# A change to a kernel

A Trainium2 kernel in Tile for eight cores. Each change is traced through the code before it is run; then its result is given, and at the end why.

## The inputs

From the reference program:

~~~python
D_MODEL = 2048
BATCH = 1
SEQ = 512
DEPTH = 2
N_REC = (DEPTH + 1) // 2
N_ATT = DEPTH // 2
RG_WIDTH = 2048
RG_HEADS = 8
RG_BLOCK = RG_WIDTH // RG_HEADS
CONV_WIDTH = 4
RG_C = 8.0
HG_HEADS = 16
HG_DK = 128
HG_DV = 128
HG_QK = HG_HEADS * HG_DK
HG_WIDTH = HG_HEADS * HG_DV
HG_CHUNK = 64
REC_IN = 2 * RG_WIDTH + 2 * HG_QK + 2 * HG_WIDTH
REC_OUT = RG_WIDTH + HG_WIDTH
REC_SPLITS = (RG_WIDTH, 2 * RG_WIDTH, 2 * RG_WIDTH + HG_QK,
              2 * RG_WIDTH + 2 * HG_QK, 2 * RG_WIDTH + 2 * HG_QK + HG_WIDTH)
ATT_HEADS = 8
ATT_DH = 128
ATT_QK = ATT_HEADS * 2 * ATT_DH
ATT_WIDTH = ATT_HEADS * 2 * ATT_DH
ATT_IN = 2 * ATT_QK + 2 * ATT_WIDTH
ATT_SPLITS = (ATT_QK, 2 * ATT_QK, 2 * ATT_QK + ATT_WIDTH)
ATT_BLOCK = 128
ROPE_DIM = ATT_DH // 4
ROPE_THETA = 500000.0
NORM_EPS = 1e-6
SUBLN_EPS = 1e-5
kernel_name = 'hybrid_rglru_hgrn2_diffattn'
_drawn_inputs = setup_float32
def setup_float32(seed: int = 0) -> dict:
    key = jax.random.key(0)
    ks = jax.random.split(key, 24)
    f32 = jnp.float32
    def nrm(k, shape, scale):
        return jax.random.normal(k, shape, f32) * scale
    u = jax.random.uniform(ks[10], (N_REC, RG_WIDTH), f32, 0.9, 0.999)
    a0 = u ** (1.0 / RG_C)
    rg_lambda = jnp.log(a0) - jnp.log1p(-a0)
    return {
        'x': nrm(ks[0], (BATCH, SEQ, D_MODEL), 1.0),
        'rec_norm': 1.0 + nrm(ks[1], (N_REC, D_MODEL), 0.01),
        'rec_w_in': nrm(ks[2], (N_REC, D_MODEL, REC_IN), D_MODEL ** -0.5),
        'rg_conv_w': nrm(ks[3], (N_REC, CONV_WIDTH, RG_WIDTH), CONV_WIDTH ** -0.5),
        'rg_conv_b': nrm(ks[4], (N_REC, RG_WIDTH), 0.01),
        'rg_w_gate_a': nrm(ks[5], (N_REC, RG_HEADS, RG_BLOCK, RG_BLOCK), RG_BLOCK ** -0.5),
        'rg_b_gate_a': nrm(ks[6], (N_REC, RG_WIDTH), 0.01),
        'rg_w_gate_x': nrm(ks[7], (N_REC, RG_HEADS, RG_BLOCK, RG_BLOCK), RG_BLOCK ** -0.5),
        'rg_b_gate_x': nrm(ks[8], (N_REC, RG_WIDTH), 0.01),
        'rg_lambda': rg_lambda,
        'hg_lb': nrm(ks[11], (N_REC, HG_QK), 0.5),
        'hg_out_norm': 1.0 + nrm(ks[12], (N_REC, HG_DV), 0.01),
        'rec_w_out': nrm(ks[13], (N_REC, REC_OUT, D_MODEL), REC_OUT ** -0.5),
        'att_norm': 1.0 + nrm(ks[14], (N_ATT, D_MODEL), 0.01),
        'att_w_in': nrm(ks[15], (N_ATT, D_MODEL, ATT_IN), D_MODEL ** -0.5),
        'att_q_norm': 1.0 + nrm(ks[16], (N_ATT, ATT_DH), 0.01),
        'att_k_norm': 1.0 + nrm(ks[17], (N_ATT, ATT_DH), 0.01),
        'att_lambda': nrm(ks[18], (N_ATT, 4, ATT_DH), 0.1),
        'att_sub_norm': 1.0 + nrm(ks[19], (N_ATT, 2 * ATT_DH), 0.01),
        'att_w_out': nrm(ks[20], (N_ATT, ATT_WIDTH, D_MODEL), ATT_WIDTH ** -0.5),
    }
def setup_float32(seed=0):
    import zlib
    import numpy as np
    out = dict(_drawn_inputs(seed))
    spreads = {}
    factors = {'rec_norm': 7.506,
     'rg_b_gate_a': 8.0,
     'rg_b_gate_x': 8.0,
     'hg_out_norm': 8.0,
     'att_norm': 8.0,
     'att_q_norm': 8.0,
     'att_k_norm': 8.0,
     'att_lambda': 2.699,
     'att_sub_norm': 8.0}
    for name, (base, spread) in spreads.items():
        noise = np.random.default_rng([zlib.crc32(name.encode()), seed]).standard_normal(out[name].shape)
        drawn = base * np.exp(spread * noise) if base else spread * noise
        out[name] = __import__('jax').numpy.asarray(drawn.astype(out[name].dtype))
    for name, factor in factors.items():
        out[name] = (out[name] * factor).astype(out[name].dtype)
    return out
def setup_inputs():
    return {k: jnp.asarray(v).astype(jnp.bfloat16) for k, v in setup_float32(0).items()}
~~~

## The kernel

This version passes the check below.

~~~python
import math
import numpy as np
import concourse.bass as bass
from concourse import mybir
AF = mybir.ActivationFunctionType
OP = mybir.AluOpType
AX = mybir.AxisListType
BF = mybir.dt.bfloat16
F16 = mybir.dt.float16
F32 = mybir.dt.float32
U8 = mybir.dt.uint8
T = 512
D = 2048
GROUPS = [list(range(8))]
LAM_INIT = 0.8 - 0.6 * math.exp(-0.3)
HSCALE = 1.0 / 16.0
XSC = 64.0
def input_shard_spec():
    ax = ("core_a", "core_b", "hbm")
    return {
        "x": (None, ax, None),
        "rg_conv_w": (None, None, ax),
        "rg_conv_b": (None, ax),
        "rg_w_gate_a": (None, ax, None, None),
        "rg_b_gate_a": (None, ax),
        "rg_w_gate_x": (None, ax, None, None),
        "rg_b_gate_x": (None, ax),
        "rg_lambda": (None, ax),
        "rec_w_out": (None, None, ax),
        "att_norm": (None, ax),
        "att_w_out": (None, None, ax),
    }
def _level_masks():
    s = np.arange(32)[:, None]
    t = np.arange(32)[None, :]
    ms = [s == t]
    h = 1
    while h <= 16:
        ms.append((s // (2 * h) == t // (2 * h)) & ((s // h) % 2 == 0) & ((t // h) % 2 == 1))
        h *= 2
    out = np.zeros((128, 6, 8, 32), np.uint8)
    for i, m in enumerate(ms):
        out[:, i, :, :] = np.tile(m.astype(np.uint8), (4, 1))[:, None, :]
    return out.reshape(128, 6 * 256)
def _rope_tables():
    half = 16
    inv = 500000.0 ** (-np.arange(0, 32, 2, dtype=np.float64) / 32)
    ang = np.arange(T, dtype=np.float64)[:, None] * inv
    cos, sin = np.cos(ang), np.sin(ang)
    cc = np.concatenate([cos, cos], 1)
    ss = np.concatenate([-sin, sin], 1)
    tab = np.stack([cc, ss], 1)
    tab = tab.reshape(4, 128, 2, 32).transpose(1, 0, 2, 3)
    return np.ascontiguousarray(tab).astype(np.float32).reshape(128, 256)
def kernel(tc, ins, outs):
    import contextlib
    import ml_dtypes
    nc = tc.nc
    V, S, G, PE, SY = nc.vector, nc.scalar, nc.gpsimd, nc.tensor, nc.sync
    out = outs[0]
    x = ins["x"]
    ET = mybir.EngineType
    bf = ml_dtypes.bfloat16
    maskb = np.where(np.arange(128)[None, :] <= np.arange(128)[:, None], 0.0, -1e30).astype(np.float32)
    c_maskb = nc.inline_tensor(maskb.astype(bf), name="c_maskb")
    c_lvl = nc.inline_tensor(_level_masks(), name="c_lvl")
    c_rope = nc.inline_tensor(_rope_tables(), name="c_rope")
    with contextlib.ExitStack() as es:
        cst = es.enter_context(tc.tile_pool(name="cst", bufs=1))
        wp = es.enter_context(tc.tile_pool(name="wp", bufs=1))
        psA = es.enter_context(tc.tile_pool(name="psA", bufs=4, space=bass.MemoryType.PSUM))
        psB = es.enter_context(tc.tile_pool(name="psB", bufs=4, space=bass.MemoryType.PSUM))
        l0 = es.enter_context(contextlib.ExitStack())
        w0 = l0.enter_context(tc.tile_pool(name="w0", bufs=1))
        def mm_ps():
            return psA.tile([128, 512], F32, name="mm", tag="mm")
        def aux_ps(dt=F32, n=512):
            return psB.tile([128, n], dt, name="aux", tag="aux")
        wz = cst.tile([128, 512], BF, name="wz")
        V.memset(wz[:], 0.0)
        ident = cst.tile([128, 128], BF, name="ident")
        prow = cst.tile([48, 128], BF, name="prow")
        lamrow = cst.tile([2, 128], BF, name="lamrow")
        xs = w0.tile([64, D], BF, name="xs", tag="s4", bufs=6)
        pida = S.partition_id()
        SY.dma_start(out=xs[:, 0:512], in_=x[0, :, 0:512])
        SY.dma_start(out=prow[0:16, :], in_=ins["rec_norm"][0, :].rearrange("(k p) -> k p", p=128))
        SY.dma_start(out=xs[:, 512:D], in_=x[0, :, 512:D])
        ones_bf = cst.tile([128, 128], BF, name="ones_bf")
        V.memset(ones_bf[:], 1.0)
        G.affine_select(out=ident[:], in_=ones_bf[:], pattern=[[-1, 128]], compare_op=OP.is_equal, fill=0.0, base=0, channel_multiplier=1)
        pid = SY.partition_id()
        w_in = ins["rec_w_in"]
        gw = {}
        def wload(name, gi, halves=1, w_t=None):
            if w_t is None:
                w_t = wp.tile([128, 16, 256], BF, name=f"w_{name}", tag="w8", bufs=6)
            v = w_in[0, :, bass.ds(pid * 256 + gi * 2048, 256)].rearrange("(k p) c -> p k c", p=128)
            n = 16 // halves
            for i in range(halves):
                SY.dma_start(out=w_t[:, i * n:(i + 1) * n, :], in_=v[:, i * n:(i + 1) * n, :])
            gw[name] = w_t
        w_f = wp.tile([128, 16, 256], BF, name="w_f", tag="w8", bufs=6)
        wf_v = w_in[0, :, bass.ds(pid * 256 + 3 * 2048, 256)].rearrange("(k p) c -> p k c", p=128)
        gw["f"] = w_f
        def wf_piece(i):
            SY.dma_start(out=w_f[:, 4 * i:4 * i + 4, :], in_=wf_v[:, 4 * i:4 * i + 4, :])
        S.dma_start(out=w_f[:, 0:4, :], in_=w_in[0, :, bass.ds(pida * 256 + 3 * 2048, 256)].rearrange("(k p) c -> p k c", p=128)[:, 0:4, :])
        S.dma_start(out=lamrow[:], in_=ins["rg_lambda"][0, :].rearrange("(m p) -> m p", p=128))
        def vec_rows(r0, ap, n):
            SY.dma_start(out=prow[r0:r0 + n, :], in_=ap)
        def load_rows():
            vec_rows(16, ins["rg_conv_w"][0, :, :].rearrange("t (m p) -> (t m) p", p=128), 8)
            vec_rows(24, ins["rg_conv_b"][0, :].rearrange("(m p) -> m p", p=128), 2)
            vec_rows(26, ins["rg_b_gate_a"][0, :].rearrange("(m p) -> m p", p=128), 2)
            vec_rows(28, ins["rg_b_gate_x"][0, :].rearrange("(m p) -> m p", p=128), 2)
            vec_rows(30, ins["hg_out_norm"][0:1, :], 1)
            vec_rows(31, ins["att_norm"][0, :].rearrange("(m p) -> m p", p=128), 2)
        NR = 33
        w_at = ins["att_w_in"]
        w_q = wp.tile([128, 16, 256], BF, name="w_q", tag="w8", bufs=6)
        wq_v = w_in[0, :, bass.ds(pid * 256 + 2 * 2048, 256)].rearrange("(k p) c -> p k c", p=128)
        identh = cst.tile([128, 128], F16, name="identh")
        V.tensor_copy(identh[:], ident[:])
        nhalf = cst.tile([128, 4], F32, name="nhalf")
        G.memset(nhalf[:], -0.5)
        def const_col(v, name):
            t_ = cst.tile([128, 1], F32, name=name)
            V.memset(t_[:], v)
            return t_
        c_tiny = const_col(1e-18, "c_tiny")
        c_one = const_col(1.0, "c_one")
        c_hgeps = const_col(128e-6, "c_hgeps")
        man = contextlib.ExitStack()
        man.enter_context(tc.manual_schedule(engines={ET.PE, ET.Activation, ET.Pool, ET.DVE, ET.SP}))
        def warm(n, w=512):
            for _ in range(n):
                wps = mm_ps()
                PE.matmul(wps[:, 0:w], lhsT=wz[:, 0:128], rhs=wz[:, 0:w], start=True, stop=True)
        class Coll:
            def __init__(self, dsts, **kw):
                self.st = contextlib.ExitStack()
                self.cc = self.st.enter_context(tc.collective(replica_groups=GROUPS, shared_outs=list(dsts), sems=len(dsts), **kw))
                self.dsts = list(dsts)
                self.i = 0
            def send(self, src, pat="R p f -> S p R f", i=None):
                i = self.i if i is None else i
                d, s = self.dsts[i], self.cc.sems[i]
                if pat is None:
                    inc = self.cc.remote_dma_broadcast_einops(d, src, remote_sem=s, rearrange="R p (S f) -> S p R f")
                else:
                    inc = self.cc.remote_dma_broadcast_einops(d, src, remote_sem=s, repeat=pat)
                self.cc.wait_inc(s, inc, acquire=[d])
                self.i += 1
            def close(self):
                self.st.close()
        hTq = [wp.tile([128, 4096], F16, name=f"hT{i}", tag="h8", bufs=2) for i in range(2)]
        hTd = [w0.tile([128, 8, 512], F16, name=f"hTd{i}") for i in range(2)]
        xo = w0.tile([64, 8, 256], BF, name="xo", tag="s4", bufs=6)
        rsb = w0.tile([128, 8, 64], F16, name="rsb")
        XC = [(0, 2), (2, 4), (4, 8), (8, 12), (12, 14), (14, 16)]
        NXC = len(XC)
        def hTc(c):
            k0, k1 = XC[c]
            return hTq[k0 // 8][:, (k0 % 8) * 512:((k1 - 1) % 8 + 1) * 512].rearrange("p (r k t) -> p r k t", r=8, t=64)
        cx = Coll([hTc(c).rearrange("p r k t -> p r (k t)") for c in range(NXC)] + [rsb[:], xo[:]])
        def hT(k):
            for c, (k0, k1) in enumerate(XC):
                if k0 <= k < k1:
                    return hTc(c)[:, :, k - k0, :]
        warm(4)
        warm(2, 128)
        grec = cst.tile([128, 16], F32, name="grec")
        ss = cst.tile([64, 2], F32, name="ss")
        rstd = cst.tile([64, 1], F32, name="rstd")
        sq1 = w0.tile([64, 1024], BF, name="sq1", tag="mx", bufs=3)
        sq2 = w0.tile([64, 1024], BF, name="sq2", tag="mx", bufs=3)
        hs = w0.tile([128, 16, 64], F16, name="hs")
        tps = []
        def xT(c):
            k0, k1 = XC[c]
            tp = aux_ps(F32, 256)
            for k in range(k0, k1):
                PE.matmul(tp[:, (k - k0) * 64:(k - k0) * 64 + 64], lhsT=xs[:, k * 128:(k + 1) * 128], rhs=ident[0:64, 0:64], start=True, stop=True)
            tps.append(tp)
        def xsend(c):
            k0, k1 = XC[c]
            n = k1 - k0
            V.tensor_tensor(hs[:, k0:k1, :], tps[c][:, 0:n * 64].rearrange("p (q t) -> p q t", q=n), grec[:, k0:k1].unsqueeze(2).to_broadcast([128, n, 64]), OP.mult)
            cx.send(hs[:, k0:k1, :].rearrange("p k t -> p (k t)"))
        def wf_gate(i, k):
            S.activation(w_f[0:1, 4 * i, 0:1], hs[0:1, k, 0:1], AF.Copy)
            wf_piece(i)
        xT(0)
        xT(1)
        p_ps = aux_ps(BF, 128)
        PE.transpose(p_ps[:, 0:16], prow[0:16, :], ident[0:16, 0:16])
        V.tensor_scalar(grec[:], p_ps[:, 0:16], 1.0 / XSC, None, OP.mult)
        warm(2)
        xsend(0)
        xsend(1)
        wf_gate(1, 1)
        wf_piece(2)
        for c in range(2, NXC):
            xT(c)
            xsend(c)
            if c == 2:
                S.activation(sq1[:], xs[:, 0:1024], AF.Square, accum_out=ss[:, 0:1])
                wf_gate(3, 7)
        S.activation(sq2[:], xs[:, 1024:2048], AF.Square, accum_out=ss[:, 1:2])
        splr = cst.tile([2, 128], BF, name="splr")
        S.activation(splr[:], lamrow[:], AF.Softplus, scale=-1.0)
        warm(2)
        ms = cst.tile([64, 1], F32, name="ms")
        V.tensor_tensor(ms[:], ss[:, 0:1], ss[:, 1:2], OP.add)
        V.tensor_scalar(ms[:], ms[:], 1.0 / D, 1e-6, OP.mult, OP.add)
        G.tensor_tensor(rstd[:], ms[:], nhalf[0:64, 0:1], OP.pow)
        dg = cst.tile([64, 64], F16, name="dg")
        V.tensor_scalar(dg[:], ident[0:64, 0:64], rstd[:], XSC, OP.mult, OP.mult)
        rsl = cst.tile([128, 64], F16, name="rsl")
        def proj_cm(name, m, mid=None):
            ps = mm_ps()
            for k in range(16):
                if k == 8 and mid is not None:
                    mid()
                if name in ("f", "q"):
                    PE.matmul(ps[:].rearrange("p (r t) -> p r t", r=8), lhsT=gw[name][:, k, m * 128:(m + 1) * 128], rhs=hT(k), start=(k == 0), stop=(k == 15))
                else:
                    PE.matmul(ps[:], lhsT=gw[name][:, k, m * 128:(m + 1) * 128], rhs=hTd[k // 8][:, k % 8, :], start=(k == 0), stop=(k == 15))
            return ps
        def big(name, dt=F32):
            return w0.tile([128, 1024], dt, name=name, tag="s4", bufs=6)
        def half(m):
            return slice(m * 512, (m + 1) * 512)
        f_ps = [mm_ps() for _ in range(2)]
        for c, (k0, k1) in enumerate(XC):
            for m in range(2):
                for k in range(k0, k1):
                    PE.matmul(f_ps[m][:].rearrange("p (r t) -> p r t", r=8), lhsT=gw["f"][:, k, m * 128:(m + 1) * 128], rhs=hT(k), start=(k == 0), stop=(k == 15))
            if c == 1:
                rp = aux_ps(F32, 64)
                PE.matmul(rp[:, 0:64], lhsT=ones_bf[0:64, :], rhs=dg[:], start=True, stop=True)
                V.tensor_copy(rsl[:], rp[:, 0:64])
                cx.send(rsl[:])
                S.activation(w_q[0:1, 0, 0:1], rsl[0:1, 0:1], AF.Copy)
        Sall = w0.tile([128, 2, 2688], F16, name="Sall")
        G.memset(Sall[:], 0.0)
        for i in range(4):
            SY.dma_start(out=w_q[:, 4 * i:4 * i + 4, :], in_=wq_v[:, 4 * i:4 * i + 4, :])
        gw["q"] = w_q
        lvlm = cst.tile([128, 6, 256], U8, name="lvlm")
        load_rows()
        SY.dma_start(out=lvlm[:], in_=c_lvl[:, :].rearrange("p (a b) -> p a b", a=6))
        wload("x", 0)
        wga = cst.tile([128, 2, 256], BF, name="wga")
        wgx = cst.tile([128, 2, 256], BF, name="wgx")
        SY.dma_start(out=wga[:], in_=ins["rg_w_gate_a"][0, 0, :, :].rearrange("(k p) c -> p k c", p=128))
        SY.dma_start(out=wgx[:], in_=ins["rg_w_gate_x"][0, 0, :, :].rearrange("(k p) c -> p k c", p=128))
        wload("rg", 1)
        wload("hg", 5)
        wload("v", 4)
        wo = wp.tile([128, 32, 256], BF, name="wo")
        SY.dma_start(out=wo[:, 0:16, :], in_=ins["rec_w_out"][0, 0:2048, :].rearrange("(k p) c -> p k c", p=128))
        SY.dma_start(out=wo[:, 16:32, :], in_=ins["rec_w_out"][0, 2048:4096, :].rearrange("(k p) c -> p k c", p=128))
        maskb_t = cst.tile([128, 128], BF, name="maskb_t")
        SY.dma_start(out=maskb_t[:], in_=c_maskb[:, :])
        rope = cst.tile([128, 4, 2, 32], F32, name="rope")
        SY.dma_start(out=rope[:], in_=c_rope[:, :].rearrange("p (a b c) -> p a b c", a=4, b=2))
        gqk = cst.tile([128, 2, 128], BF, name="gqk")
        for i, nm in enumerate(("att_q_norm", "att_k_norm")):
            SY.dma_start(out=gqk[:, i, :], in_=ins[nm][0, :].partition_broadcast(128))
        gsub = cst.tile([128, 256], BF, name="gsub")
        SY.dma_start(out=gsub[:], in_=ins["att_sub_norm"][0, :].partition_broadcast(128))
        alam = cst.tile([128, 4, 128], BF, name="alam")
        SY.dma_start(out=alam[:], in_=ins["att_lambda"][0, :, :].rearrange("a b -> (a b)").partition_broadcast(128).rearrange("p (a b) -> p a b", a=4))
        awo = wp.tile([128, 16, 256], BF, name="awo")
        SY.dma_start(out=awo[:], in_=ins["att_w_out"][0, :, :].rearrange("(k p) c -> p k c", p=128))
        Tt = big("Tt")
        KG = big("KG")
        rsf = rsb[:].rearrange("p r t -> p (r t)")
        def rscale(ps):
            t_ = w0.tile([128, 512], F32, name="cacc", tag="cacc", bufs=2)
            V.tensor_tensor(t_[:], ps[:], rsf, OP.mult)
            return t_
        def hdense(c):
            k0, k1 = XC[c]
            V.tensor_tensor(hTd[k0 // 8][:, k0 % 8:(k1 - 1) % 8 + 1, :].rearrange("p k (r t) -> p k r t", r=8), hTc(c).rearrange("p r k t -> p k r t"), rsb[:].unsqueeze(1).to_broadcast([128, k1 - k0, 8, 64]), OP.mult)
        for c in range(2):
            hdense(c)
        for m in range(2):
            fs = rscale(f_ps[m])
            S.activation(KG[:, half(m)], fs[:], AF.Sigmoid, scale=-1.0)
            S.activation(Tt[:, half(m)], fs[:], AF.Sigmoid)
        for c in range(2, NXC):
            hdense(c)
        sp4 = cst.tile([128, 2], F32, name="sp4")
        sp4n = cst.tile([128, 2], F32, name="sp4n")
        qs = big("qs")
        QF = big("QF")
        qb = w0.tile([128, 1024], BF, name="qb", tag="mx", bufs=3)
        kb_ = w0.tile([128, 1024], BF, name="kb_", tag="mx", bufs=3)
        for m in range(2):
            ps = proj_cm("q", m)
            if m == 0:
                p_ps3 = aux_ps(BF, 128)
                PE.transpose(p_ps3[:, 0:2], splr[:], ident[0:2, 0:2])
                V.tensor_scalar(sp4[:], p_ps3[:, 0:2], 4.0, None, OP.mult)
                V.tensor_scalar(sp4n[:], p_ps3[:, 0:2], -4.0, None, OP.mult)
            S.activation(qs[:, half(m)], rscale(ps)[:], AF.Silu)
            V.tensor_tensor(QF[:, half(m)], qs[:, half(m)], Tt[:, half(m)], OP.mult)
            G.tensor_copy(kb_[:, half(m)], KG[:, half(m)])
            G.tensor_copy(qb[:, half(m)], qs[:, half(m)])
        p_ps2 = aux_ps(BF, 128)
        PE.transpose(p_ps2[:, 0:NR], prow[0:NR, :], ident[0:NR, 0:NR])
        pc = cst.tile([128, NR], F32, name="pc")
        V.tensor_copy(pc[:], p_ps2[:, 0:NR])
        cw = lambda tap, m: pc[:, 16 + tap * 2 + m:17 + tap * 2 + m]
        cb = lambda m: pc[:, 24 + m:25 + m]
        hb = cst.tile([128, 4], F32, name="hb")
        V.tensor_scalar(hb[:], pc[:, 26:30], 0.5, None, OP.mult)
        gatt = cst.tile([128, 2], F32, name="gatt")
        V.tensor_scalar(gatt[:], pc[:, 31:33], HSCALE, None, OP.mult)
        cx.send(xs[:], pat=None)
        cx.close()
        man.close()
        man.enter_context(tc.manual_schedule(engines={ET.PE, ET.Activation, ET.Pool, ET.SP}))
        es.enter_context(man)
        acc = w0.tile([128, 256], F16, name="acc")
        Sv = Sall[:, :, 0:2560].rearrange("p h (i c) -> p h i c", c=640)
        Sv1 = Sall[:, :, 128:2688].rearrange("p h (i c) -> p h i c", c=1280)
        def small_level(idx, kt, qt):
            ps = aux_ps(F32, 256)
            for b in range(8):
                for g in range(4):
                    c0 = b * 128 + g * 32
                    PE.matmul(ps[32 * g:32 * g + 32, b * 32:b * 32 + 32], lhsT=kt[:, c0:c0 + 32], rhs=qt[:, c0:c0 + 32], start=True, stop=True, tile_position=(0, 32 * g))
            if idx == 0:
                V.tensor_tensor(acc[:], ps[:, 0:256], lvlm[:, 0, :], OP.mult)
            else:
                V.copy_predicated(acc[:], lvlm[:, idx, :], ps[:, 0:256])
        lv = {"T": Tt, "tn": 1024, "mx": None}
        def level_prep(h):
            n = 1024 // (2 * h)
            mx = w0.tile([128, 1024], BF, name="mxl", tag="mx", bufs=3)
            mv = mx[:].rearrange("p (n two h) -> p n two h", two=2, h=h)
            kv = KG[:].rearrange("p (n two h) -> p n two h", two=2, h=h)
            qv = QF[:].rearrange("p (n two h) -> p n two h", two=2, h=h)
            S.activation(mv[:, :, 0, :], kv[:, :, 0, :], AF.Copy)
            G.tensor_copy(mv[:, :, 1, :], qv[:, :, 1, :])
            if h < 256:
                Tcur, tn = lv["T"], lv["tn"]
                tv = Tcur[:, 0:tn].rearrange("p (n two) -> p n two", two=2)
                V.tensor_tensor(kv[:, :, 0, :], kv[:, :, 0, :], tv[:, :, 1:2].to_broadcast([128, n, h]), OP.mult)
                G.tensor_tensor(qv[:, :, 1, :], qv[:, :, 1, :], tv[:, :, 0:1].to_broadcast([128, n, h]), OP.mult)
                Tn = w0.tile([128, 512], F32, name="Tn", tag="Tn", bufs=2)
                V.tensor_tensor(Tn[:, 0:tn // 2].unsqueeze(2), tv[:, :, 0:1], tv[:, :, 1:2], OP.mult)
                lv["T"], lv["tn"] = Tn, tn // 2
            return mx
        def level_mm(h, mx):
            if h <= 16:
                small_level({1: 1, 2: 2, 4: 3, 8: 4, 16: 5}[h], mx, mx)
            elif h == 32:
                ps = aux_ps()
                for b in range(8):
                    for g in (0, 2):
                        c0 = b * 128 + g * 32
                        PE.matmul(ps[32 * g:32 * g + 32, b * 32:b * 32 + 32], lhsT=mx[:, c0:c0 + 32], rhs=mx[:, c0 + 32:c0 + 64], start=True, stop=True, tile_position=(0, 32 * g))
                for g in (0, 2):
                    V.tensor_copy(Sv[32 * g:32 * g + 32, :, :, 32 * g + 32:32 * g + 64], ps[32 * g:32 * g + 32, 0:256].rearrange("p (h i c) -> p h i c", h=2, i=4))
            elif h == 64:
                ps = aux_ps()
                for b in range(8):
                    c0 = b * 128
                    PE.matmul(ps[0:64, b * 64:b * 64 + 64], lhsT=mx[:, c0:c0 + 64], rhs=mx[:, c0 + 64:c0 + 128], start=True, stop=True)
                V.tensor_copy(Sv[0:64, :, :, 64:128], ps[0:64, :].rearrange("p (h i c) -> p h i c", h=2, i=4))
            elif h == 128:
                ps = aux_ps()
                for b in range(4):
                    c0 = b * 256
                    PE.matmul(ps[:, b * 128:b * 128 + 128], lhsT=mx[:, c0:c0 + 128], rhs=mx[:, c0 + 128:c0 + 256], start=True, stop=True)
                V.tensor_copy(Sv1[:, :, :, 0:128], ps[:].rearrange("p (h i c) -> p h i c", h=2, i=2))
            else:
                for hd in range(2):
                    ps = aux_ps()
                    for i in range(2):
                        c0 = hd * 512 + i * 128
                        PE.matmul(ps[:, i * 256:i * 256 + 256], lhsT=mx[:, c0:c0 + 128], rhs=mx[:, hd * 512 + 256:hd * 512 + 512], start=True, stop=True)
                    dst = Sall[:, hd, 256:256 + 1024].rearrange("p (i c) -> p i c", c=512)[:, :, 0:256]
                    V.tensor_copy(dst, ps[:].rearrange("p (i c) -> p i c", i=2))
        pend = []
        hs = [1, 2, 4, 8, 16, 32, 64, 128, 256]
        def level_step():
            if pend:
                level_mm(*pend.pop())
            if hs:
                h = hs.pop(0)
                pend.append((h, level_prep(h)))
        xc = [w0.tile([128, 512], F16, name=f"xc{m}") for m in range(2)]
        def conv(m, ps):
            cacc = w0.tile([128, 512], F32, name="cacc", tag="cacc", bufs=2)
            V.tensor_scalar(cacc[:], ps[:], cw(3, m), cb(m), OP.mult, OP.add)
            for sft in (1, 2):
                V.scalar_tensor_tensor(cacc[:, sft:], ps[:, 0:512 - sft], cw(3 - sft, m), cacc[:, sft:], OP.mult, OP.add)
            V.tensor_copy(xc[m][:, 0:3], cacc[:, 0:3])
            V.scalar_tensor_tensor(xc[m][:, 3:], ps[:, 0:509], cw(0, m), cacc[:, 3:], OP.mult, OP.add)
        def first_levels():
            level_step()
            small_level(0, kb_, qb)
        ps = proj_cm("x", 0, mid=first_levels)
        conv(0, ps)
        ps = proj_cm("x", 1, mid=level_step)
        conv(1, ps)
        level_step()
        thr = big("thr")
        ix = big("ix")
        wt = big("wt")
        def gates(m):
            ps = mm_ps()
            for k in range(2):
                PE.matmul(ps[:], lhsT=wga[:, k, m * 128:(m + 1) * 128], rhs=xc[k][:], start=(k == 0), stop=(k == 1))
            S.activation(thr[:, half(m)], ps[:], AF.Tanh, scale=0.5, bias=hb[:, m:m + 1])
            ps = mm_ps()
            for k in range(2):
                PE.matmul(ps[:], lhsT=wgx[:, k, m * 128:(m + 1) * 128], rhs=xc[k][:], start=(k == 0), stop=(k == 1))
            S.activation(ix[:, half(m)], ps[:], AF.Tanh, scale=0.5, bias=hb[:, 2 + m:3 + m])
            S.activation(wt[:, half(m)], thr[:, half(m)], AF.Tanh, scale=sp4[:, m:m + 1], bias=sp4[:, m:m + 1])
            V.scalar_tensor_tensor(ix[:, half(m)], ix[:, half(m)], 1.0, xc[m][:], OP.add, OP.mult)
        YO = (2, 3, 0, 1)
        aw = {}
        def awload(name, gi, gate=None):
            w_t = wp.tile([128, 16, 256], BF, name=f"aw_{name}", tag="w8", bufs=6)
            if gate is not None:
                S.activation(w_t[0:1, 0, 0:1], gate, AF.Copy)
            src = w_at[0, :, bass.ds(pid * 256 + gi * 2048, 256)].rearrange("(k p) c -> p k c", p=128)
            for i in range(4):
                SY.dma_start(out=w_t[:, 4 * i:4 * i + 4, :], in_=src[:, 4 * i:4 * i + 4, :])
            aw[name] = w_t
        ya = [w0.tile([128, 512], F16, name=f"ya{m}") for m in range(2)]
        yb = [w0.tile([128, 512], F16, name=f"yb{m}") for m in range(2)]
        def recur(m):
            l1 = w0.tile([128, 512], F32, name="l1", tag="rgt", bufs=4)
            l2 = w0.tile([128, 512], F32, name="l2", tag="rgt", bufs=4)
            a_ = w0.tile([128, 512], F32, name="a_", tag="rgt", bufs=4)
            h_ = w0.tile([128, 512], F32, name="h_", tag="rgt", bufs=4)
            S.activation(l1[:], wt[:, half(m)], AF.Ln, scale=0.5, bias=c_tiny[:])
            S.activation(l2[:], wt[:, half(m)], AF.Ln, scale=1.0, bias=c_one[:])
            V.tensor_tensor(l1[:], l1[:], l2[:], OP.subtract)
            S.activation(a_[:], thr[:, half(m)], AF.Exp, scale=sp4n[:, m:m + 1], bias=sp4n[:, m:m + 1])
            S.activation(l1[:], l1[:], AF.Exp, scale=0.5)
            V.tensor_tensor(l1[:], l1[:], ix[:, half(m)], OP.mult)
            V.tensor_tensor_scan(h_[:], a_[:], l1[:], 0.0, OP.mult, OP.add)
            V.tensor_tensor(ya[m][:], h_[:], sgr[m][:], OP.mult)
            cy.send(ya[m][:])
        sgr = [w0.tile([128, 512], F16, name=f"sgr{m}") for m in range(2)]
        sgh = [w0.tile([128, 512], F16, name=f"sgh{m}") for m in range(2)]
        ps = proj_cm("rg", 0, mid=level_step)
        S.activation(sgr[0][:], ps[:], AF.Silu)
        level_step()
        gates(0)
        def mid_rg():
            level_step()
            gates(1)
        ps = proj_cm("rg", 1, mid=mid_rg)
        S.activation(sgr[1][:], ps[:], AF.Silu)
        S.preload_act_table_set("natural_log_exp_and_others")
        level_step()
        yall = [wp.tile([128, 8, 512], F16, name=f"yall{i}", tag="w8", bufs=6) for i in range(4)]
        cy = Coll([yall[i][:] for i in YO])
        hps0 = proj_cm("hg", 0, mid=level_step)
        level_step()
        recur(0)
        hps1 = proj_cm("hg", 1, mid=level_step)
        recur(1)
        S.activation(sgh[0][:], hps0[:], AF.Silu)
        S.activation(sgh[1][:], hps1[:], AF.Silu)
        S.preload_act_table_set("natural_log_exp_and_others")
        while pend or hs:
            level_step()
        for g in range(4):
            src = acc[32 * g:32 * g + 32, :].rearrange("p (h i c) -> p h i c", h=2, i=4)
            dst = Sv[32 * g:32 * g + 32, :, :, 32 * g:32 * g + 32]
            V.tensor_copy(dst, src)
        awload("q", 0)
        vt = w0.tile([128, 2, 512], F16, name="vt")
        vps = {}
        def vproj(hd, j0, j1):
            if hd not in vps:
                vps[hd] = mm_ps()
            ps = vps[hd]
            for j in range(j0, j1):
                for k in range(16):
                    PE.matmul(ps[:, j * 128:j * 128 + 128], lhsT=hTd[k // 8][:, k % 8, j * 128:(j + 1) * 128], rhs=gw["v"][:, k, hd * 128:(hd + 1) * 128], start=(k == 0), stop=(k == 15))
            if j1 == 4:
                V.tensor_copy(vt[:, hd, :], ps[:])
        ops = [None, None]
        def av(hd):
            o_ps = mm_ps()
            for i in range(4):
                PE.matmul(o_ps[:, i * 128:512], lhsT=vt[:, hd, i * 128:(i + 1) * 128], rhs=Sall[:, hd, i * 640:i * 512 + 512], start=(i == 0), stop=(i == 3))
            ops[hd] = o_ps
        def hgout(hd):
            o_ps = ops[hd]
            osq = w0.tile([128, 512], BF, name="osq", tag="osq", bufs=2)
            S.activation(osq[:], o_ps[:], AF.Square)
            ssp = aux_ps()
            PE.matmul(ssp[:], lhsT=ones_bf[:], rhs=osq[:], start=True, stop=True)
            rs = w0.tile([128, 512], F32, name="hrs", tag="hrs", bufs=2)
            S.activation(rs[:], ssp[:], AF.Ln, scale=1.0 / 128, bias=c_hgeps[:])
            S.activation(rs[:], rs[:], AF.Exp, scale=-0.5)
            V.tensor_tensor(rs[:], rs[:], sgh[hd][:], OP.mult)
            V.scalar_tensor_tensor(yb[hd][:], o_ps[:], pc[:, 30:31], rs[:], OP.mult, OP.mult)
            cy.send(yb[hd][:])
        vproj(0, 0, 4)
        vproj(1, 0, 2)
        av(0)
        vproj(1, 2, 3)
        hgout(0)
        vproj(1, 3, 4)
        xp = [mm_ps() for _ in range(2)]
        def resid(m):
            for r in range(8):
                PE.matmul(xp[m][:, r * 64:r * 64 + 64], lhsT=xo[:, r, m * 128:(m + 1) * 128], rhs=ident[0:64, 0:64], start=(r == 0), stop=False, skip_group_check=True)
        def oproj(pi, m, stop=False, r0=0, r1=8):
            for r in range(r0, r1):
                k = (16 if pi < 2 else 0) + 2 * r + (pi % 2)
                PE.matmul(xp[m][:], lhsT=wo[:, k, m * 128:(m + 1) * 128], rhs=yall[pi][:, r, :], start=False, stop=(stop and r == 7), skip_group_check=True)
        h1u = [cst.tile([128, 512], F16, name=f"h1u{m}") for m in range(2)]
        x1b = [cst.tile([128, 512], BF, name=f"x1b{m}") for m in range(2)]
        x1q = [cst.tile([128, 512], BF, name=f"x1q{m}") for m in range(2)]
        h1a = [wp.tile([128, 8, 512], F16, name=f"h1a{i}", tag="h8", bufs=2) for i in range(2)]
        ssl = cst.tile([128, 4], F32, name="ssl")
        ss8 = cst.tile([128, 8, 4], F32, name="ss8")
        def x1_post(m):
            V.tensor_scalar(h1u[m][:], xp[m][:], gatt[:, m:m + 1], None, OP.mult)
            ch.send(h1u[m][:])
            S.activation(x1b[m][:], xp[m][:], AF.Copy)
            S.activation(x1q[m][:], x1b[m][:], AF.Square)
        resid(0)
        oproj(YO[0], 0, r1=4)
        av(1)
        oproj(YO[0], 0, r0=4)
        hgout(1)
        oproj(YO[1], 0)
        resid(1)
        oproj(YO[0], 1)
        oproj(YO[2], 0)
        oproj(YO[1], 1, r1=4)
        oproj(YO[3], 0, stop=True)
        awload("k", 1, gate=yall[YO[3]][0:1, 0, 0:1])
        cy.close()
        ch = Coll([h1a[0][:], h1a[1][:], ss8[:]])
        x1_post(0)
        oproj(YO[1], 1, r0=4)
        oproj(YO[2], 1)
        oproj(YO[3], 1, stop=True)
        x1_post(1)
        l0.close()
        w1 = es.enter_context(tc.tile_pool(name="w1", bufs=1))
        man.close()
        man.enter_context(tc.manual_schedule(engines={ET.PE, ET.Activation, ET.Pool, ET.DVE, ET.SP}))
        qk_ps = {}
        def qkproj(i, j):
            if i == 0:
                qk_ps[j] = mm_ps()
            for r in range(8):
                k = 2 * r + i
                lh = h1a[i][:, r, j * 128:(j + 1) * 128]
                first, last = (i == 0 and r == 0), (i == 1 and r == 7)
                PE.matmul(qk_ps[j][:, 0:256], lhsT=lh, rhs=aw["q"][:, k, :], start=first, stop=last, skip_group_check=True)
                PE.matmul(qk_ps[j][:, 256:512], lhsT=lh, rhs=aw["k"][:, k, :], start=False, stop=last, skip_group_check=True)
        ms1 = w1.tile([128, 4], F32, name="ms1")
        epsq = w1.tile([128, 4], F32, name="epsq")
        rs16 = w1.tile([128, 4], F32, name="rs16")
        hrs = w1.tile([128, 4], F32, name="hrs1")
        def stats():
            V.reduce_sum(ms1[:], ss8[:].rearrange("p r f -> p f r"), axis=AX.X)
            V.tensor_scalar(ms1[:], ms1[:], 1.0 / D, 1e-6, OP.mult, OP.add)
            V.tensor_scalar(epsq[:], ms1[:], 1e-6 * HSCALE * HSCALE, None, OP.mult)
            G.tensor_tensor(rs16[:], ms1[:], nhalf[:], OP.pow)
        def stats2():
            V.tensor_scalar(rs16[:], rs16[:], 1.0 / HSCALE, None, OP.mult)
            V.tensor_scalar(hrs[:], rs16[:], 0.5, None, OP.mult)
        qkT = w1.tile([128, 4, 512], F16, name="qkT")
        qscale = 128 ** -0.5
        sqvt, r4t, qnt, att, attnT, yy, ot, rot, pt, lt, gpt, tht = ({} for _ in range(12))
        def sq(j):
            sqvt[j] = w1.tile([128, 512], F32, name="sqv", tag="sqv", bufs=2)
            S.activation(sqvt[j][:], qk_ps[j][:], AF.Square)
        def n1(j):
            r4 = r4t[j] = w1.tile([128, 4], F32, name="r4", tag="r4", bufs=2)
            V.reduce_sum(r4[:], sqvt[j][:].rearrange("p (a b) -> p a b", a=4), axis=AX.X)
            V.tensor_scalar(r4[:], r4[:], 1.0 / 128, epsq[:, j:j + 1], OP.mult, OP.add)
            S.activation(r4[:], r4[:], AF.Ln)
            S.activation(r4[:], r4[:], AF.Exp, scale=-0.5)
        def n2(j):
            r4 = r4t[j]
            qn = qnt[j] = w1.tile([128, 4, 128], F16, name="qn", tag="qn", bufs=2)
            for i in range(4):
                V.scalar_tensor_tensor(qn[:, i, :], qk_ps[j][:, i * 128:(i + 1) * 128], r4[:, i:i + 1], gqk[:, i // 2, :], OP.mult, OP.mult)
            rA = w1.tile([128, 4, 32], F32, name="rA", tag="rA", bufs=2)
            rB = w1.tile([128, 4, 32], F32, name="rB", tag="rB", bufs=2)
            ccb = rope[:, j, 0:1, :].to_broadcast([128, 4, 32])
            V.tensor_tensor(rA[:], qn[:, :, 0:32], ccb, OP.mult)
            V.tensor_tensor(rB[:, :, 0:16], qn[:, :, 16:32], rope[:, j, 1:2, 0:16].to_broadcast([128, 4, 16]), OP.mult)
            V.tensor_tensor(rB[:, :, 16:32], qn[:, :, 0:16], rope[:, j, 1:2, 16:32].to_broadcast([128, 4, 16]), OP.mult)
            V.tensor_tensor(qn[:, :, 0:32], rA[:], rB[:], OP.add)
        def qk_T(j):
            tp = aux_ps(F16, 512)
            for i in range(4):
                PE.transpose(tp[:, i * 128:(i + 1) * 128], qnt[j][:, i, :], identh[:])
            S.activation(qkT[:, :, j * 128:(j + 1) * 128], tp[:].rearrange("p (a b) -> p a b", a=4), AF.Copy)
        def scores(j):
            n = (j + 1) * 128
            pt[j], lt[j] = [], []
            for i in range(2):
                sc = aux_ps()
                PE.matmul(sc[:, 0:n], lhsT=qkT[:, i, j * 128:(j + 1) * 128], rhs=qkT[:, 2 + i, 0:n], start=True, stop=False)
                PE.matmul(sc[:, j * 128:n], lhsT=ident[:], rhs=maskb_t[:], start=False, stop=True)
                nm = w1.tile([128, 1], F32, name="nm", tag="nm", bufs=4)
                V.reduce_max(nm[:], sc[:, 0:n], axis=AX.X)
                V.tensor_scalar(nm[:], nm[:], -qscale, None, OP.mult)
                p_ = w1.tile([128, 512], F16, name="p_", tag="p_", bufs=4)
                l_ = w1.tile([128, 1], F32, name="l_", tag="l_", bufs=4)
                S.activation(p_[:, 0:n], sc[:, 0:n], AF.Exp, scale=qscale, bias=nm[:], accum_out=l_[:])
                pt[j].append(p_)
                lt[j].append(l_)
        def comb(j):
            n = (j + 1) * 128
            pr, lr = pt[j], lt[j]
            V.reciprocal(lr[0][:], lr[0][:])
            V.tensor_scalar(pr[0][:, 0:n], pr[0][:, 0:n], lr[0][:], None, OP.mult)
            V.reciprocal(lr[1][:], lr[1][:])
            V.tensor_tensor(lr[1][:], lr[1][:], nlam[:], OP.mult)
            at = att[j] = w1.tile([128, 512], F16, name="at", tag="at", bufs=2)
            V.scalar_tensor_tensor(at[:, 0:n], pr[1][:, 0:n], lr[1][:], pr[0][:, 0:n], OP.mult, OP.add)
        def at_T(j):
            n = (j + 1) * 128
            tp = aux_ps(F16, 512)
            for kb in range(j + 1):
                PE.transpose(tp[:, kb * 128:(kb + 1) * 128], att[j][:, kb * 128:(kb + 1) * 128], identh[:])
            aT = attnT[j] = w1.tile([128, 512], F16, name=f"aT{j}")
            S.activation(aT[:, 0:n], tp[:, 0:n], AF.Copy)
        va = w1.tile([128, 4, 256], F16, name="va")
        Gt = w1.tile([128, 4, 256], F16, name="Gt")
        def hproj(name, j):
            ps = mm_ps()[:, 0:256]
            for k2 in range(16):
                i, r = k2 // 8, k2 % 8
                PE.matmul(ps, lhsT=h1a[i][:, r, j * 128:(j + 1) * 128], rhs=aw[name][:, 2 * r + i, :], start=(k2 == 0), stop=(k2 == 15))
            return ps
        def vj(j):
            ps = hproj("v", j)
            S.activation(va[:, j, :], ps, AF.Copy, scale=rs16[:, j:j + 1])
        def gj(j):
            ps = gpt[j] = hproj("g", j)
            tht[j] = w1.tile([128, 256], F32, name="th", tag="th", bufs=2)
            S.activation(tht[j][:], ps, AF.Tanh, scale=hrs[:, j:j + 1])
        def gate(j):
            gx = w1.tile([128, 256], F32, name="gx", tag="gx", bufs=2)
            V.scalar_tensor_tensor(gx[:], gpt[j], hrs[:, j:j + 1], gsl[:], OP.mult, OP.mult)
            V.scalar_tensor_tensor(Gt[:, j, :], tht[j][:], 1.0, gx[:], OP.add, OP.mult)
        y1a = [wp.tile([128, 2, 8, 256], F16, name=f"y1a{i}", tag="w8", bufs=6) for i in range(2)]
        def pv(j):
            o_ps = ot[j] = aux_ps(F32, 256)
            for kb in range(j + 1):
                PE.matmul(o_ps[:, 0:256], lhsT=attnT[j][:, kb * 128:(kb + 1) * 128], rhs=va[:, kb, :], start=(kb == 0), stop=(kb == j))
            osq = w1.tile([128, 256], F32, name="osq1", tag="osq1", bufs=2)
            so = w1.tile([128, 1], F32, name="so", tag="so", bufs=2)
            S.activation(osq[:], o_ps[:, 0:256], AF.Square, accum_out=so[:])
            V.tensor_scalar(so[:], so[:], 1.0 / 256, 1e-5, OP.mult, OP.add)
            ro = rot[j] = w1.tile([128, 1], F32, name="ro", tag="ro", bufs=2)
            G.tensor_tensor(ro[:], so[:], nhalf[:, 0:1], OP.pow)
        def yj(j):
            y_ = yy[j] = w1.tile([128, 256], F16, name="y_", tag="y_", bufs=2)
            V.scalar_tensor_tensor(y_[:], ot[j][:, 0:256], rot[j][:], Gt[:, j, :], OP.mult, OP.mult)
        def y_T(j):
            tp = aux_ps(F16, 256)
            for m in range(2):
                PE.transpose(tp[:, m * 128:(m + 1) * 128], yy[j][:, m * 128:(m + 1) * 128], identh[:])
            yT = w1.tile([128, 256], F16, name="yT", tag="yT", bufs=4)
            V.tensor_copy(yT[:], tp[:, 0:256])
            cf.send(yT[:], i=j)
        fos = {}
        def fproj(j, c0, c1):
            ps = mm_ps()
            ms_ = [m for m in range(2) if c0 < (m + 1) * 128 and c1 > m * 128]
            for i, m in enumerate(ms_):
                PE.matmul(ps[:, i * 128:i * 128 + 128], lhsT=x1b[m][:, j * 128:(j + 1) * 128], rhs=ident[:], start=(i == 0), stop=False, skip_group_check=True)
            for k in range(16):
                r, m = k // 2, k % 2
                PE.matmul(ps[:, 0:c1 - c0], lhsT=y1a[j // 2][:, j % 2, r, m * 128:(m + 1) * 128], rhs=awo[:, k, c0:c1], start=False, stop=(k == 15), skip_group_check=True)
            return ps
        def final(j, late=False):
            fo = w1.tile([128, 256], BF, name="fo", tag="fo", bufs=4)
            fos[j] = fo
            if j < 3:
                ps = fproj(j, 0, 256)
                V.tensor_copy(fo[:], ps[:, 0:256])
                if not late:
                    cf.send(fo[:], i=4 + j)
            else:
                for m in range(2):
                    ps = fproj(j, m * 128, m * 128 + 128)
                    V.tensor_copy(fo[:, m * 128:m * 128 + 128], ps[:, 0:128])
                    cf.send(fo[:, m * 128:m * 128 + 128], i=7 + m)
        nlam = cst.tile([128, 1], F32, name="nlam")
        lprod = cst.tile([128, 2, 128], F32, name="lprod")
        lsum = cst.tile([128, 2], F32, name="lsum")
        alv = alam[:].rearrange("p (a two) d -> p a two d", two=2)
        V.tensor_tensor(lprod[:], alv[:, :, 0, :], alv[:, :, 1, :], OP.mult)
        V.reduce_sum(lsum[:], lprod[:], axis=AX.X)
        S.activation(lsum[:], lsum[:], AF.Exp)
        V.tensor_tensor(nlam[:], lsum[:, 1:2], lsum[:, 0:1], OP.subtract)
        V.tensor_scalar(nlam[:], nlam[:], -LAM_INIT, None, OP.add)
        gsl = cst.tile([128, 256], F32, name="gsl")
        V.tensor_scalar(gsl[:], gsub[:], 1.0 - LAM_INIT, None, OP.mult)
        qkproj(0, 0)
        st_ps = aux_ps(F32, 4)
        for j in range(4):
            for m in range(2):
                PE.matmul(st_ps[:, j:j + 1], lhsT=x1q[m][:, j * 128:(j + 1) * 128], rhs=ones_bf[:, 0:1], start=(m == 0), stop=(m == 1))
        V.tensor_copy(ssl[:], st_ps[:, 0:4])
        ch.send(ssl[:])
        ch.close()
        qkproj(0, 1)
        qkproj(1, 0)
        awload("v", 2, gate=h1a[1][0:1, 0, 0:1])
        awload("g", 3)
        sq(0)
        stats()
        n1(0)
        qkproj(1, 1)
        sq(1)
        n2(0)
        qkproj(0, 2)
        n1(1)
        stats2()
        qk_T(0)
        qkproj(1, 2)
        n2(1)
        sq(2)
        scores(0)
        n1(2)
        qkproj(0, 3)
        qk_T(1)
        comb(0)
        n2(2)
        qkproj(1, 3)
        sq(3)
        fin = [wp.tile([128, 2, 8, 256], BF, name=f"fin{i}", tag="w8", bufs=6) for i in range(2)]
        fd = [fin[0][:, 0], fin[0][:, 1], fin[1][:, 0], fin[1][:, 1, :, 0:128], fin[1][:, 1, :, 128:256]]
        cf = Coll([y1a[j // 2][:, j % 2] for j in range(4)] + fd)
        at_T(0)
        scores(1)
        n1(3)
        vj(0)
        qk_T(2)
        comb(1)
        n2(3)
        S.preload_act_table_set("exp_and_others")
        vj(1)
        at_T(1)
        scores(2)
        gj(0)
        qk_T(3)
        gate(0)
        comb(2)
        pv(0)
        vj(2)
        scores(3)
        yj(0)
        at_T(2)
        gj(1)
        y_T(0)
        pv(1)
        gate(1)
        comb(3)
        yj(1)
        vj(3)
        gj(2)
        y_T(1)
        at_T(3)
        gate(2)
        pv(2)
        yj(2)
        final(0)
        y_T(2)
        gj(3)
        gate(3)
        pv(3)
        yj(3)
        final(1, late=True)
        y_T(3)
        cf.send(fos[1][:], i=5)
        final(2)
        final(3)
        cf.close()
        for j in range(3):
            SY.dma_start(out=out[0, j * 128:(j + 1) * 128, :], in_=fin[j // 2][:, j % 2].rearrange("p r c -> p (r c)"))
        SY.dma_start(out=out[0, 384:512, :], in_=fin[1][:, 1].rearrange("p r c -> p (r c)"))
~~~

## The check

Each version is built for the chip and then run in the instruction-level simulator with its race detector on. The run must end, and the outputs must be finite and agree with the reference within bounds. A version can fail by a data race, a semaphore race, a deadlock, NaN or inf, wrong values, a read of memory that it has not written, or a refusal by the build. The simulator fills memory that was never written with NaN and refuses most reads of bytes that still belong to an earlier tile. Tile gives a tile its slot at its first write; tiles of one tag take their slots in the order in which the code first writes them, while other ready work may be reordered; a deadlock over slots is found when the kernel is built.

## Change 1, to the kernel above

~~~diff
--- before.py
+++ after.py
@@ -1,6 +1,7 @@
 import math
 import numpy as np
 import concourse.bass as bass
+from concourse.libnrt import PhysicalAddress, get_dma_mask_from_physical, logical_to_physical_core_id
 from concourse import mybir
 AF = mybir.ActivationFunctionType
 OP = mybir.AluOpType
@@ -690,19 +691,25 @@
                 r, m = k // 2, k % 2
                 PE.matmul(ps[:, 0:c1 - c0], lhsT=y1a[j // 2][:, j % 2, r, m * 128:(m + 1) * 128], rhs=awo[:, k, c0:c1], start=False, stop=(k == 15), skip_group_check=True)
             return ps
-        def final(j, late=False):
+        def final(j):
             fo = w1.tile([128, 256], BF, name="fo", tag="fo", bufs=4)
             fos[j] = fo
             if j < 3:
                 ps = fproj(j, 0, 256)
                 V.tensor_copy(fo[:], ps[:, 0:256])
-                if not late:
-                    cf.send(fo[:], i=4 + j)
             else:
                 for m in range(2):
                     ps = fproj(j, m * 128, m * 128 + 128)
                     V.tensor_copy(fo[:, m * 128:m * 128 + 128], ps[:, 0:128])
-                    cf.send(fo[:, m * 128:m * 128 + 128], i=7 + m)
+            if j == 0:
+                cf.send(fo[:], i=4)
+        qkproj(0, 0)
+        st_ps = aux_ps(F32, 4)
+        for j in range(4):
+            for m in range(2):
+                PE.matmul(st_ps[:, j:j + 1], lhsT=x1q[m][:, j * 128:(j + 1) * 128], rhs=ones_bf[:, 0:1], start=(m == 0), stop=(m == 1))
+        V.tensor_copy(ssl[:], st_ps[:, 0:4])
+        ch.send(ssl[:])
         nlam = cst.tile([128, 1], F32, name="nlam")
         lprod = cst.tile([128, 2, 128], F32, name="lprod")
         lsum = cst.tile([128, 2], F32, name="lsum")
@@ -714,13 +721,6 @@
         V.tensor_scalar(nlam[:], nlam[:], -LAM_INIT, None, OP.add)
         gsl = cst.tile([128, 256], F32, name="gsl")
         V.tensor_scalar(gsl[:], gsub[:], 1.0 - LAM_INIT, None, OP.mult)
-        qkproj(0, 0)
-        st_ps = aux_ps(F32, 4)
-        for j in range(4):
-            for m in range(2):
-                PE.matmul(st_ps[:, j:j + 1], lhsT=x1q[m][:, j * 128:(j + 1) * 128], rhs=ones_bf[:, 0:1], start=(m == 0), stop=(m == 1))
-        V.tensor_copy(ssl[:], st_ps[:, 0:4])
-        ch.send(ssl[:])
         ch.close()
         qkproj(0, 1)
         qkproj(1, 0)
@@ -789,11 +789,24 @@
         gate(3)
         pv(3)
         yj(3)
-        final(1, late=True)
+        final(1)
         y_T(3)
-        cf.send(fos[1][:], i=5)
         final(2)
         final(3)
+        man.close()
+        own = [(1, 0, 256), (2, 0, 256), (3, 0, 128), (3, 128, 256)]
+        for arm in tc.SwitchCoreId([ET.Pool]):
+            base = arm.logical - arm.logical % 8
+            phys = [logical_to_physical_core_id(base + r, arm.node_id_4) for r in range(8)]
+            masks = [get_dma_mask_from_physical(p, phys[0]) for p in phys]
+            r = arm.logical % 8
+            assert phys[r] == arm.pa.phys, (phys, arm.pa)
+            dst = PhysicalAddress.from_phys(phys[0])
+            for n, (j, c0, c1) in enumerate(own):
+                cf.cc.remote_dma(fin[j // 2][:, j % 2, r, c0:c1], fos[j][:, c0:c1], remote_sem=cf.cc.sems[5 + n], pid=dst.pnc, routing_id=dst.rid, dma_engine_mask=masks[r])
+            if r == 0:
+                for n, (j, c0, c1) in enumerate(own):
+                    cf.cc.wait_inc(cf.cc.sems[5 + n], sum(bin(m).count("1") for m in masks), acquire=[fd[1 + n]])
         cf.close()
         for j in range(3):
             SY.dma_start(out=out[0, j * 128:(j + 1) * 128, :], in_=fin[j // 2][:, j % 2].rearrange("p r c -> p (r c)"))
~~~

### Trace

**Step 1. The hunks in order.**
- Import: adds `PhysicalAddress`, `get_dma_mask_from_physical` and `logical_to_physical_core_id`.
- `final`: the `late` flag is gone. The sends on indices 5, 6, 7 and 8 are removed, and only `if j == 0: cf.send(fo[:], i=4)` stays. This touches `fo` (tag `fo`, 4 buffers), `fin` and `cf.cc.sems[4..8]`.
- `qkproj(0, 0)`, `st_ps`, the copy to `ssl` and `ch.send(ssl[:])` move above the `nlam`/`gsl` block. This touches one `mm` bank, one `aux` bank and `ch` sem 2.
- Tail: `final(1)` replaces the late form and `cf.send(fos[1][:], i=5)` is deleted. `man.close()` is added, then a per-core switch on Pool with four `remote_dma` calls, and waits only for `r == 0`. The `out` DMAs on SY are unchanged.

**Step 2. The moved statistics block.** Does anything in it read a value that the `nlam` block made? `qkproj(0, 0)` reads `h1a[0]`, `aw["q"]` and `aw["k"]`. The `st_ps` matmuls read `x1q[m]` and `ones_bf`. `x1q` is written in `x1_post`, before `l0.close()`. The `nlam` block reads `alam` and `gsub`, both loaded near the start. `nlam` is first read in `comb(0)` and `gsl` in `gate(0)`, both later. `ch` counts its sends: 0 and 1 in `x1_post`, and 2 here, so `ss8` is still the target. The move closes on those operands.

**Step 3. PSUM in the moved block.** `st_ps` is 4 fp32 columns of one `aux` bank. Pairs with `start=(m == 0)` go to column j and finish before the next j begins. For j=1, `start` clears the bits of the bank but not the data, and column 0 is already complete. The copy follows all eight matmuls. The values hold.

**Step 4. Lifetime of `fos`.** Tag `fo` has 4 buffers, and `final` takes exactly four tiles, j = 0, 1, 2, 3. The remote DMAs read `fos[1]`, `fos[2]`, `fos[3][:, 0:128]` and `fos[3][:, 128:256]` after all four are written by `V.tensor_copy`. No fifth tile reuses a slot. The sources are [128, 256] or [128, 128] BF and sit in SBUF, so a DMA may read them.

**Step 5. Shapes and destinations.** `fin[i]` is [128, 2, 8, 256]. For n=0, (j=1): `fin[0][:, 1, r, 0:256]` is [128, 256] and equals the source. For n=1, (j=2): `fin[1][:, 0, r, 0:256]`. For n=2: `fin[1][:, 1, r, 0:128]`. For n=3, the last: `fin[1][:, 1, r, 128:256]`. The offset r is the sender's rank, so eight senders fill eight disjoint slices. `fd[1 + n]` names `fin[0][:, 1]`, `fin[1][:, 0]` and the two halves of `fin[1][:, 1]`, which match.

**Step 6. Semaphores on core 0.** Sems 0-3 serve the four `y_T` sends and sem 4 serves `final(0)`. Sems 5, 6, 7 and 8 serve n = 0..3, and `cf` has 4 + 5 = 9 destinations, so index 8 exists. Each sender r uses `masks[r]`, and the wait is the sum of bits over all eight masks. A count per engine bit agrees with that sum, and each sem carries one stream, so no other increment can meet the wait. The body of `remote_dma` is not printed, and the number it really posts cannot be read here.

**Step 7. Who receives.** The destination is `dst = PhysicalAddress.from_phys(phys[0])`, outside any test on r. For r=0 the data goes to rank 0 itself. For r=3 it goes to rank 0. For r=7 it goes to rank 0. So on ranks 1-7 no DMA, local or remote, writes `fin[0][:, 1]`, `fin[1][:, 0]` or `fin[1][:, 1]`. The deleted broadcasts `cf.send(..., i=5..8)` were the only writers there. The waits went too: `if r == 0:` guards all four `wait_inc` calls.

**Step 8. Who reads.** Are the output DMAs restricted to rank 0? The switch loop ends before `cf.close()`. After it come `for j in range(3): SY.dma_start(out=out[0, j * 128:(j + 1) * 128, :], in_=fin[j // 2][:, j % 2]...)` and the row 384:512 DMA, with no guard. Ranks 1-7 execute them all.
- j=0 reads `fin[0][:, 0]`, filled by the broadcast on sem 4. It is good on every rank.
- j=1 reads `fin[0][:, 1]`, 8 x 256 x 2 = 4096 bytes per partition, never written on rank 1.
- j=2 reads `fin[1][:, 0]`, the same.
- The last reads `fin[1][:, 1]`, the same.

**Step 9. What lies in those bytes.** `fin` has tag `w8` with 6 slots of 8192 bytes. The first six tiles are `w_f`, `w_q`, `w_x`, `w_rg`, `w_hg` and `w_v`. Then come four `yall`, `aw_q`, `aw_k`, `aw_v`, `aw_g`, two `y1a` and two `fin`. That makes 16 tiles, so both `fin` tiles stand on reused slots. On ranks 1-7 those halves hold bytes of an earlier weight or `yall` tile. The simulator refuses such a read. Were it allowed, rows 128-511 on those ranks would hold foreign values.

**Step 10. Could that be harmless?** If only rank 0's output is compared, the comparison itself would not notice, but the read on ranks 1-7 still happens, because the DMA is issued there. The printed lines contain no fill of `fin`.

**Step 11. Remaining places.** `man.close()` stands before the switch, and `es` closing it again finds an empty stack, as at the earlier `man.close()` calls. Pool as issuer is SBUF to SBUF without PSUM, and no `transpose` DMA is in flight beside the remote writes, so the hang described in the Trainium skill's "Debugging Trainium Hangs" has no trigger. The readiness of core 0's `fin` for remote writes comes from the collective opened by `cf`. Its handshake lines are not shown.

**Step 12. Weighing.** Rank 0 looks complete. Ranks 1-7 read three quarters of `fin` with no writer, on every schedule, at the j=1 output DMA. A build refusal in the switch or a miscounted wait rests on unseen lines. The forecast is a read of bytes never written for this tile, still those of an earlier one. A pass remains possible only if such reads on the other ranks are not held against the kernel.

Verdict before the run: it reads memory that it has not written, or goes out of bounds (chance of passing: 23 in 100).

### Result

The version read memory that it had not written, or went out of bounds.

~~~text
concourse.bass_interp.WorkerFailure: Worker process crashed during simulation: 2 (exit code 1), 3 (exit code 1), 4 (exit code 1), 5 (exit code 1), 6 (exit code 1), 7 (exit code 1), 8 (exit code 1)
Worker 2 raised RuntimeError: Attempt to read data for sbuf tensor fin0_1459 (id: 165) accessed memory that's potentially conflicting with
- aw_q_900 (line 432, id: 110)
(The other workers' errors are in this exception's `raised`, and on stderr.)
~~~

## Trying a fix

Step 8 found it: workers 2 to 8, ranks 1-7, crash, likely on reading the unfilled part of `fin0`, whose slot last held `aw_q`. Since `dst` is rank 0 alone, the `out` DMAs belong in its arm, behind that arm's counts; a memset would only hide missing data.

~~~diff
--- before.py
+++ after.py
@@ -808,6 +808,6 @@
                 for n, (j, c0, c1) in enumerate(own):
                     cf.cc.wait_inc(cf.cc.sems[5 + n], sum(bin(m).count("1") for m in masks), acquire=[fd[1 + n]])
+                for j in range(3):
+                    G.dma_start(out=out[0, j * 128:(j + 1) * 128, :], in_=fin[j // 2][:, j % 2].rearrange("p r c -> p (r c)"))
+                G.dma_start(out=out[0, 384:512, :], in_=fin[1][:, 1].rearrange("p r c -> p (r c)"))
         cf.close()
-        for j in range(3):
-            SY.dma_start(out=out[0, j * 128:(j + 1) * 128, :], in_=fin[j // 2][:, j % 2].rearrange("p r c -> p (r c)"))
-        SY.dma_start(out=out[0, 384:512, :], in_=fin[1][:, 1].rearrange("p r c -> p (r c)"))
~~~

Only rank 0 now reads `fin`, after the counts its arm announces on sems 5 to 8; Pool, the switch's engine, issues these DMAs after rank 0's own sends, so waiting there blocks none of them. The main risk is that ranks 1-7 no longer write `out`, which fails if their copies are compared. The number that `remote_dma` posts is a second risk. The gather to rank 0 suggests that its output is the one read. Chance of passing: 56 in 100.

The patched version passed the check.

The pass confirms that the refused reads are gone and that rank 0's waits cover its gathered data; the patched version was not run on a chip. It cures the fault: no rank reads `fin` without a writer. It gives up the stores to `out` on ranks 1-7, whose copies are likely not compared, and the `out` DMAs' place on SY. `cf.send(fo[:], i=4)` still broadcasts to ranks that no longer read it.

## Why change 1 failed

The deciding rule, from the check's text, is that the simulator refuses most reads of bytes that still belong to an earlier tile. Before the change, the `cf.send` calls on indices 5 to 8 filled these bytes on all eight ranks. The join pads the count on ranks 1 to 7, but a count moves no data. A chip would likely store stale bytes on those ranks and leave rank 0 intact (not run).

The trace in hindsight. The forecast was right, and by the true cause. Steps 7 and 8 decided it.

Step 9 is false in "That makes 16 tiles": 6 + 4 + 4 + 2 + 2 = 18. The finding survives, since the `fin` tiles are the 17th and 18th.

Step 11 is false in "finds an empty stack, as at the earlier `man.close()` calls": each earlier close is followed by `man.enter_context(...)`, so only the new one leaves the stack empty.

Step 12 is inexact in "at the j=1 output DMA": that DMA reads one of the three unwritten quarters, and the j=2 DMA and the last one read the other two, as step 8 lists.

Steps 6 and 11 left the increment count and the handshake to lines not printed; the patched version's pass settles both for the simulator. In that version ranks 1-7 store nothing to `out`, so step 10's doubt is likely true: only rank 0's output is compared.

To carry over. When a broadcast to all cores becomes a send to one core, check every unguarded read of the destination on the cores that no longer receive, here the output DMAs after the switch.
